# Earlier and reordered weight-unit splits around the two mixers and the first expert, and an uneven share of depthwise taps for the tensor engine

A Trainium2 kernel in raw Bass, reviewed for correctness before it was run.

## The reference

~~~python
import math
import jax, jax.numpy as jnp
from jax import lax
import numpy as np
D_MODEL = 1024
BATCH = 1
SEQ = 256
DEPTH = 2
D_RNN = D_MODEL
RG_HEADS = 4
RG_BLOCK = D_RNN // RG_HEADS
RG_CONV_WIDTH = 4
RG_C = 8.0
D_CONV = D_MODEL
CONV_KERNEL = 31
D_FF = D_MODEL * 7 // 2
N_EXPERTS = 8
TOP_K = 2
D_FF_EXPERT = D_MODEL * 7 // 2
RMS_EPS = 1e-6
LN_EPS = 1e-5
kernel_name = "hybrid_rglru_conformer_moe_trunk"
def rms_norm(x, g):
    x32 = x.astype(jnp.float32)
    y = x32 * lax.rsqrt(jnp.mean(x32 * x32, axis=-1, keepdims=True) + RMS_EPS)
    return (y * g.astype(jnp.float32)).astype(x.dtype)
def layer_norm(x, g, b):
    x32 = x.astype(jnp.float32)
    mu = jnp.mean(x32, axis=-1, keepdims=True)
    xc = x32 - mu
    var = jnp.mean(xc * xc, axis=-1, keepdims=True)
    y = xc * lax.rsqrt(var + LN_EPS) * g.astype(jnp.float32) + b.astype(jnp.float32)
    return y.astype(x.dtype)
def causal_depthwise_conv(x, w, b):
    width, chans = w.shape
    y = lax.conv_general_dilated(
        x, w[:, None, :].astype(x.dtype), window_strides=(1,), padding=[(width - 1, 0)],
        dimension_numbers=("NWC", "WIO", "NWC"), feature_group_count=chans)
    return y + b
def rg_lru(x, gate_a_w, gate_a_b, gate_x_w, gate_x_b, lam):
    bsz, seq, ch = x.shape
    xh = x.reshape(bsz, seq, RG_HEADS, RG_BLOCK)
    r = jax.nn.sigmoid((jnp.einsum("bshi,hij->bshj", xh, gate_a_w) + gate_a_b).astype(jnp.float32))
    i = jax.nn.sigmoid((jnp.einsum("bshi,hij->bshj", xh, gate_x_w) + gate_x_b).astype(jnp.float32))
    r = r.reshape(bsz, seq, ch)
    i = i.reshape(bsz, seq, ch)
    log_a = -RG_C * r * jax.nn.softplus(-lam.astype(jnp.float32))
    a = jnp.exp(log_a)
    mult = jnp.sqrt(-jnp.expm1(2.0 * log_a))
    u = mult * (i * x.astype(jnp.float32))
    def combine(left, right):
        a1, b1 = left
        a2, b2 = right
        return a1 * a2, a2 * b1 + b2
    _, h = lax.associative_scan(combine, (a, u), axis=1)
    return h.astype(x.dtype)
def recurrent_block(h, w_in, conv_w, conv_b, ga_w, ga_b, gx_w, gx_b, lam, w_out):
    proj = jnp.einsum("bsd,dn->bsn", h, w_in)
    y_branch, x_branch = jnp.split(proj, 2, axis=-1)
    y_branch = jax.nn.gelu(y_branch, approximate=True)
    x_branch = causal_depthwise_conv(x_branch, conv_w, conv_b)
    x_branch = rg_lru(x_branch, ga_w, ga_b, gx_w, gx_b, lam)
    return jnp.einsum("bsn,nd->bsd", y_branch * x_branch, w_out)
def conformer_conv_module(h, w_pw1, b_pw1, dw_w, dw_b, ln_g, ln_b, w_pw2, b_pw2):
    u = jnp.einsum("bsd,dn->bsn", h, w_pw1) + b_pw1
    val, gate = jnp.split(u, 2, axis=-1)
    u = val * jax.nn.sigmoid(gate)
    u = causal_depthwise_conv(u, dw_w, dw_b)
    u = layer_norm(u, ln_g, ln_b)
    u = jax.nn.silu(u)
    return jnp.einsum("bsn,nd->bsd", u, w_pw2) + b_pw2
def swiglu(h, w_gate_up, w_down):
    gu = h @ w_gate_up
    g, up = jnp.split(gu, 2, axis=-1)
    return (jax.nn.silu(g) * up) @ w_down
def moe_swiglu(h, router, w_gate_up, w_down):
    bsz, seq, d = h.shape
    hf = h.reshape(bsz * seq, d)
    logits = (hf @ router).astype(jnp.float32)
    vals, idx = lax.top_k(logits, TOP_K)
    weights = jax.nn.softmax(vals, axis=-1)
    gates = jnp.sum(jax.nn.one_hot(idx, N_EXPERTS, dtype=jnp.float32) * weights[..., None], axis=1)
    gates = gates.astype(hf.dtype)
    y = jnp.zeros_like(hf)
    for e in range(N_EXPERTS):
        y = y + gates[:, e:e + 1] * swiglu(hf, w_gate_up[e], w_down[e])
    return y.reshape(bsz, seq, d)
def setup_inputs(seed: int = 0) -> dict:
    key = jax.random.key(seed)
    ks = jax.random.split(key, 32)
    f32 = jnp.float32
    n_even = (DEPTH + 1) // 2
    n_odd = DEPTH // 2
    def nrm(k, shape, fan_in):
        return jax.random.normal(k, shape, f32) * (fan_in ** -0.5)
    def small(k, shape, scale=0.02):
        return jax.random.normal(k, shape, f32) * scale
    u = jax.random.uniform(ks[11], (n_even, D_RNN), f32, minval=0.9, maxval=0.999)
    rec_lambda = jnp.log(u) - jnp.log1p(-u)
    return {
        "x": jax.random.normal(ks[0], (BATCH, SEQ, D_MODEL), f32),
        "norm_mix": 1.0 + small(ks[1], (DEPTH, D_MODEL)),
        "norm_ffn": 1.0 + small(ks[2], (DEPTH, D_MODEL)),
        "norm_out": 1.0 + small(ks[3], (D_MODEL,)),
        "rec_w_in": nrm(ks[4], (n_even, D_MODEL, 2 * D_RNN), D_MODEL),
        "rec_conv_w": nrm(ks[5], (n_even, RG_CONV_WIDTH, D_RNN), RG_CONV_WIDTH),
        "rec_conv_b": small(ks[6], (n_even, D_RNN)),
        "rec_gate_a_w": nrm(ks[7], (n_even, RG_HEADS, RG_BLOCK, RG_BLOCK), RG_BLOCK),
        "rec_gate_a_b": small(ks[8], (n_even, RG_HEADS, RG_BLOCK)),
        "rec_gate_x_w": nrm(ks[9], (n_even, RG_HEADS, RG_BLOCK, RG_BLOCK), RG_BLOCK),
        "rec_gate_x_b": small(ks[10], (n_even, RG_HEADS, RG_BLOCK)),
        "rec_lambda": rec_lambda,
        "rec_w_out": nrm(ks[12], (n_even, D_RNN, D_MODEL), D_RNN),
        "ffn_w_gate_up": nrm(ks[13], (n_even, D_MODEL, 2 * D_FF), D_MODEL),
        "ffn_w_down": nrm(ks[14], (n_even, D_FF, D_MODEL), D_FF),
        "cnv_w_pw1": nrm(ks[15], (n_odd, D_MODEL, 2 * D_CONV), D_MODEL),
        "cnv_b_pw1": small(ks[16], (n_odd, 2 * D_CONV)),
        "cnv_dw_w": nrm(ks[17], (n_odd, CONV_KERNEL, D_CONV), CONV_KERNEL),
        "cnv_dw_b": small(ks[18], (n_odd, D_CONV)),
        "cnv_ln_g": 1.0 + small(ks[19], (n_odd, D_CONV)),
        "cnv_ln_b": small(ks[20], (n_odd, D_CONV)),
        "cnv_w_pw2": nrm(ks[21], (n_odd, D_CONV, D_MODEL), D_CONV),
        "cnv_b_pw2": small(ks[22], (n_odd, D_MODEL)),
        "moe_router": nrm(ks[23], (n_odd, D_MODEL, N_EXPERTS), D_MODEL),
        "moe_w_gate_up": nrm(ks[24], (n_odd, N_EXPERTS, D_MODEL, 2 * D_FF_EXPERT), D_MODEL),
        "moe_w_down": nrm(ks[25], (n_odd, N_EXPERTS, D_FF_EXPERT, D_MODEL), D_FF_EXPERT),
    }
def reference(x, norm_mix, norm_ffn, norm_out, rec_w_in, rec_conv_w, rec_conv_b,
              rec_gate_a_w, rec_gate_a_b, rec_gate_x_w, rec_gate_x_b, rec_lambda, rec_w_out,
              ffn_w_gate_up, ffn_w_down, cnv_w_pw1, cnv_b_pw1, cnv_dw_w, cnv_dw_b,
              cnv_ln_g, cnv_ln_b, cnv_w_pw2, cnv_b_pw2, moe_router, moe_w_gate_up, moe_w_down):
    h = x
    for layer in range(DEPTH):
        j = layer // 2
        if layer % 2 == 0:
            h = h + recurrent_block(rms_norm(h, norm_mix[layer]), rec_w_in[j], rec_conv_w[j],
                                    rec_conv_b[j], rec_gate_a_w[j], rec_gate_a_b[j],
                                    rec_gate_x_w[j], rec_gate_x_b[j], rec_lambda[j], rec_w_out[j])
            h = h + swiglu(rms_norm(h, norm_ffn[layer]), ffn_w_gate_up[j], ffn_w_down[j])
        else:
            h = h + conformer_conv_module(rms_norm(h, norm_mix[layer]), cnv_w_pw1[j], cnv_b_pw1[j],
                                          cnv_dw_w[j], cnv_dw_b[j], cnv_ln_g[j], cnv_ln_b[j],
                                          cnv_w_pw2[j], cnv_b_pw2[j])
            h = h + moe_swiglu(rms_norm(h, norm_ffn[layer]), moe_router[j], moe_w_gate_up[j],
                               moe_w_down[j])
    return rms_norm(h, norm_out)
_drawn_inputs = setup_inputs
def setup_inputs(seed=0):
    import zlib
    import numpy as np
    out = dict(_drawn_inputs(seed))
    spreads = {}
    factors = {'norm_out': 27.07,
     'rec_gate_a_b': 8.0,
     'rec_gate_x_b': 8.0,
     'cnv_ln_b': 2.967,
     'cnv_b_pw1': 3.46,
     'cnv_dw_b': 2.718,
     'cnv_ln_g': 2.818}
    for name, (base, spread) in spreads.items():
        noise = np.random.default_rng([zlib.crc32(name.encode()), seed]).standard_normal(out[name].shape)
        drawn = base * np.exp(spread * noise) if base else spread * noise
        out[name] = __import__('jax').numpy.asarray(drawn.astype(out[name].dtype))
    for name, factor in factors.items():
        out[name] = (out[name] * factor).astype(out[name].dtype)
    return out
~~~

## The kernel before

This version passed the check below.

Parts that the change does not touch are left out, as marked.

~~~python
import concourse.bass as bass
from concourse import mybir
from contextlib import ExitStack
F32 = mybir.dt.float32
F32R = mybir.dt.float32r
I32 = mybir.dt.int32
ACT = mybir.ActivationFunctionType
ALU = mybir.AluOpType
AX = mybir.AxisListType
P = 128
D = 1024
SEQ = 256
TT = SEQ // P
KT = D // P
FF = D * 7 // 2
NC = 512
NB = FF // NC
HEADS = 4
NE = 8
REC_TAPS = 4
DW_TAPS = 31
RMS_EPS = 1e-6
LN_EPS = 1e-5
RAW = 6
PARTS = 3
UNIT = 2048
BLOCK_UNITS = 6
EXPERT_UNITS = NB * BLOCK_UNITS
V_MIX, V_FFN, V_CW, V_CB, V_GA, V_GX, V_LAM = 0, 2, 4, 8, 9, 10, 11
V_PW, V_DW, V_DWB, V_LNG, V_LNB = 12, 14, 45, 46, 47
NV = 48
U_IN = 0
U_GATES = 6
U_Y1 = 8
U_OUT = 10
U_FFN = 14
U_PW1 = U_FFN + EXPERT_UNITS
U_PW2 = U_PW1 + 8
U_MOE = U_PW2 + 4
N_UNITS = U_MOE + NE * EXPERT_UNITS
TURN_BANKS = ((0, 1, 2, 3), (0, 2, 1, 3), (4, 6, 5, 7))
LAST_BANKS = (6, 0)
PE_TAPS = 14
def build(nc, A, out):
    ctx = ExitStack()
    with ctx:
        def sem(name):
            return ctx.enter_context(nc.semaphore(name))
        def sb(name, shape, dt=F32, stack=ctx):
            return stack.enter_context(nc.sbuf_tensor(name, shape, dt))
        raw = sb("raw", [P, RAW, UNIT])
        w_hi = sb("w_hi", [P, PARTS, UNIT], F32R)
        w_lo = sb("w_lo", [P, PARTS, UNIT], F32R)
        res = sb("res", [P, TT, D])
        ident = sb("ident", [P, P])
        colv = sb("colv", [P, KT, NV])
        ss = sb("ss", [P, 2, TT])
        router = sb("router", [P, KT, NE])
# ... lines 59 to 125 left out
        ps = ctx.enter_context(nc.psum_tensor("ps", [P, 8, NC], F32))
# ... lines 127 to 239 left out
        def _(pool):
            nc.gpsimd.memset(ident[:], 0.0).then_inc(pool_step, 1)
            pool.wait_ge(pool_step, 1)
            nc.gpsimd.affine_select(out=ident[:], in_=ident[:], compare_op=ALU.not_equal, fill=1.0, base=0,
# ... lines 244 to 257 left out
            root_of_var(2)
            nc.gpsimd.memset(upad[:, :, 0:DW_TAPS - 1], 0.0).then_inc(consts, 1)
            nc.gpsimd.memset(mean_w[:], 1.0 / D).then_inc(consts, 1)
            pool.wait_ge(lnv_ready, 1)
# ... lines 262 to 275 left out
        def _(act):
# ... lines 277 to 283 left out
            def split_hi(base, rounds=0):
                slot_n, part = base % RAW, base % PARTS
                act.wait_ge(unit_landed[slot_n], 16 * (base // RAW + 1) + 16 * rounds)
                if base >= PARTS:
                    act.wait_ge(units_used, base - (PARTS - 1) + RAW * rounds)
                nc.scalar.activation(w_hi[:, part, :], raw[:, slot_n, :], ACT.Copy).then_inc(hi_ready, 1)
            def half_squares(c, keep):
                for t in range(TT):
# ... lines 292 to 301 left out
            def norm_hi(n, vrow):
                act.wait_ge(colv_ready, 1)
                for k in range(KT):
                    act.wait_ge(norm_t, 4 * n + k // 2 + 1)
                    nc.scalar.activation(xt_hi[:, k, :], ps[:, TURN_BANKS[n][k // 2], (k % 2) * SEQ:(k % 2 + 1) * SEQ], ACT.Copy,
                                         scale=colv[:, k, vrow:vrow + 1]).then_inc(xt_hi_ready, 1)
            norm_square(0, normed)
            split_hi(0)
# ... lines 310 to 314 left out
            def x_evac(g):
                act.wait_ge(units_used, 2 * g + 2)
                b = 4 - 4 * g
                nc.scalar.activation(xpad[:, 4 * g:4 * g + 4, REC_TAPS - 1:], ps[:, b:b + 4, 0:SEQ], ACT.Copy).then_inc(x_out, 1)
            def xc_round(g):
                act.wait_ge(conv_done, g + 1)
                nc.scalar.activation(xc_hi[:, 4 * g:4 * g + 4, :], xc[:, 4 * g:4 * g + 4, :], ACT.Copy).then_inc(xc_hi_r, 1)
            def y_evac(g, used):
                act.wait_ge(units_used, used)
                b = 4 - 4 * g
                nc.scalar.activation(yb[:, 4 * g:4 * g + 4, :], ps[:, b:b + 4, 0:SEQ], ACT.Gelu_apprx_tanh).then_inc(y_out, 1)
            def gate_evac(g, dst, bank, vrow, ready):
                for k in range(4 * g, 4 * g + 4):
                    nc.scalar.activation(dst[:, k, :], ps[:, bank + k // 2, (k % 2) * SEQ:(k % 2 + 1) * SEQ], ACT.Sigmoid,
                                         bias=colv[:, k, vrow:vrow + 1]).then_inc(ready, 1)
            x_evac(0)
            split_hi(4), split_hi(5)
# ... lines 332 to 341 left out
            split_hi(9)
            act.wait_ge(units_used, U_GATES + 2)
            gate_evac(0, ig, 4, V_GX, i_out)
            gate_evac(1, ig, 4, V_GX, i_out)
            split_hi(10)
            act.wait_ge(lam_ready, 1)
            act.wait_ge(r_out, KT)
            for g in range(2):
                s = slice(4 * g, 4 * g + 4)
                for k in range(4 * g, 4 * g + 4):
                    nc.scalar.activation(rtmp[:, k, :], rg[:, k, :], ACT.Exp, scale=sp[:, 0, k:k + 1]).then_inc(decay_ready, 1)
                if g == 1:
                    act.wait_ge(z_ready, 1)
                    nc.scalar.activation(xc_hi[:, 0:4, :], yb[:, 0:4, :], ACT.Copy).then_inc(z_hi_r, 1)
                    split_hi(11)
                for k in range(4 * g, 4 * g + 4):
                    nc.scalar.activation(rg[:, k, :], rg[:, k, :], ACT.Tanh, scale=sp[:, 7, k:k + 1]).then_inc(tau_ready, 1)
                act.wait_ge(tau_ready, 4 * g + 4)
                nc.scalar.activation(root[:, s, :], rg[:, s, :], ACT.Sqrt).then_inc(root_ready, 1)
            y_evac(1, U_Y1 + 2)
            split_hi(12)
            act.wait_ge(z_ready, 2)
            nc.scalar.activation(xc_hi[:, 4:8, :], yb[:, 4:8, :], ACT.Copy).then_inc(z_hi_r, 1)
            split_hi(13)
            split_hi(14), split_hi(15)
            norm_hi(1, V_FFN)
            norm_square(1, normed_f)
            split_hi(16)
            def silu_gates(j, gate_done):
                act.wait_ge(units_used, gate_done)
                for t in range(TT):
                    nc.scalar.activation(sil[:, t, :], ps[:, 2 * t, :], ACT.Silu, scale=rstd[:, t:t + 1]).then_inc(f_sil, 1)
            def round_hidden(j):
                for t in range(TT):
                    act.wait_ge(f_t, TT * j + t + 1)
                    nc.scalar.activation(ht_hi[:, t, :, :], ps[:, 2 * t + 1, :].rearrange("p (q n) -> p q n", q=4),
                                         ACT.Copy).then_inc(f_hthi, 1)
            split_hi(U_FFN + 3)
            act.wait_ge(rstd_ready, 2)
            silu_gates(0, U_FFN + 2)
            with act.Fori(1, NB) as j:
                first = U_FFN - 2
                for k in range(3):
                    split_hi(first + k, j)
                round_hidden(j - 1)
                split_hi(first + 3, j), split_hi(first + 4, j)
                silu_gates(j, first + 2 + RAW * j)
                split_hi(first + 5, j)
            split_hi(U_PW1 - 2), split_hi(U_PW1 - 1)
            round_hidden(NB - 1)
            split_hi(U_PW1), split_hi(U_PW1 + 1)
            norm_square(2, normed_c)
            split_hi(U_PW1 + 2)
            act.dma_start(bias_row[:, :], A["cnv_b_pw2"][0:1, :].broadcast_to([P, D])).then_inc(late_landed, 16)
            norm_hi(2, V_MIX + 1)
            split_hi(U_PW1 + 3)
            for g in range(2):
                act.wait_ge(units_used, U_PW1 + 4 * g + 2)
                for i in range(4):
                    if g:
                        act.wait_ge(c_u, i + 1)
                    nc.scalar.activation(sig[:, i, :], ps[:, i, 0:SEQ], ACT.Sigmoid,
                                         bias=colv[:, 4 * g + i, V_PW + 1:V_PW + 2]).then_inc(c_sig, 1)
                for u in range(U_PW1 + 4 + 4 * g, U_PW1 + 8 + 4 * g - g):
                    split_hi(u)
            for k in range(KT):
                for i in range(PE_TAPS):
                    n = k * PE_TAPS + i
                    if n >= 4:
                        act.wait_ge(diag_used, n - 3)
                    nc.scalar.activation(diag[:, n % 4, :], ident[:], ACT.Copy,
                                         scale=colv[:, k, V_DW + i:V_DW + i + 1]).then_inc(diag_ready, 1)
            for g in range(2):
                s = slice(4 * g, 4 * g + 4)
                act.wait_ge(centred, g + 1)
                nc.scalar.activation(sq[:, s, :], dw[:, s, :], ACT.Square).then_inc(sq_ready, 1)
            for k in range(KT):
                act.wait_ge(ln_done, k // 2 + 1)
                nc.scalar.activation(act_c[:, k, :], sq[:, k, :], ACT.Silu, scale=colv[:, k, V_LNG:V_LNG + 1],
                                     bias=colv[:, k, V_LNB:V_LNB + 1]).then_inc(silu_c, 1)
                if k % 4 == 3:
                    g = k // 4
                    s = slice(4 * g, 4 * g + 4)
                    act.wait_ge(silu_c, k + 1)
                    nc.scalar.activation(z_hi[:, s, :], act_c[:, s, :], ACT.Copy).then_inc(cz_hi, 1)
            split_hi(U_PW2 + 3)
            act.wait_ge(res_ready, 5)
            half_squares(0, normed_f)
            act.wait_ge(units_used, U_MOE)
            act.dma_start(grow[:, :], A["norm_ffn"][1:2, :].broadcast_to([P, D])).then_inc(late_landed, 16)
            for b in range(4):
                if b == 2:
                    act.wait_ge(res_ready, 6)
                    half_squares(1, normed_f)
                act.wait_ge(xr_t, b + 1)
                nc.scalar.activation(routed_t[:, b, :], ps[:, 4 + b, :], ACT.Copy).then_inc(xr_out, 1)
            act.wait_ge(xs_ready, 1)
            nc.scalar.activation(xs_hi[:, 0, :], normed_f[:, 0, :], ACT.Copy).then_inc(xs_hi_r, 1)
            act.wait_ge(logits_t, 1)
            nc.scalar.activation(logit_rows[:, :], ps[0:NE, 0, 0:SEQ], ACT.Copy).then_inc(logit_rows_r, 1)
            act.wait_ge(xs_ready, 2)
            nc.scalar.activation(xs_hi[:, 1, :], normed_f[:, 1, :], ACT.Copy).then_inc(xs_hi_r, 1)
            act.wait_ge(lmax_r, 1)
            nc.scalar.activation(gate[:, :, :], gate[:, :, :], ACT.Exp).then_inc(exp_l, 1)
            def expert_pass(p, first):
                n0, s0 = p * NE, p * NE * NB
                y0, a0 = p * (NE + 1), p * TT * (NE + 1)
                def tokens_in(n, between=None):
                    if not isinstance(n, int) or n > 0:
                        act.wait_ge(units_used, RAW * (NB * n - 1) + first + 2)
                    for h in range(2):
                        if h and between is not None:
                            split_hi(between)
                        act.wait_ge(gathered, 2 * n + h + 1 + 2 * p * (NE + 1))
                        nc.scalar.activation(xe_hi[:, 4 * h:4 * h + 4, :].rearrange("p k n -> p (k n)"),
                                             ps[:, 6 + h, :], ACT.Copy).then_inc(xe_hi_r, 1)
                def silu(s, gate_done):
                    act.wait_ge(units_used, gate_done)
                    if not isinstance(s, int) or s > 0:
                        act.wait_ge(m_hid, s0 + s)
                    nc.scalar.activation(sil[:, 0, :], ps[:, 0, :], ACT.Silu).then_inc(m_sil, 1)
                def round_hidden(s):
                    act.wait_ge(m_t, s0 + 1 + s)
                    nc.scalar.activation(ht_hi[:, 0, :, :].rearrange("p q n -> p (q n)"), ps[:, 2, :],
                                         ACT.Copy).then_inc(m_hthi, 1)
                def round_output(e, used):
                    act.wait_ge(units_used, used)
                    nc.scalar.activation(ye_hi[:, :], ps[:, 4:6, :].rearrange("p b n -> p (b n)"), ACT.Copy).then_inc(ye_hi_r, 1)
                def keep_place(e, scattered_before):
                    if scattered_before is not None:
                        act.wait_ge(scattered, scattered_before)
                    act.wait_ge(pick_t, e + 1 + p * (NE + 1))
                    nc.scalar.activation(place_e[:, :, :].rearrange("p t n -> p (t n)"), ps[:, 3, 0:TT * P],
                                         ACT.Copy).then_inc(place_r, 1)
                def step(e, j, output_of_last=False, skip=0):
                    s = NB * e + j
                    for k in range(skip, 2):
                        split_hi(first - 2 + k, s)
                    if output_of_last:
                        round_output(e - 1, first - 2 + RAW * s)
                    for k in (2, 3):
                        split_hi(first - 2 + k, s)
                    silu(s, first + RAW * s)
                    round_hidden(s - 1)
                    for k in (4, 5):
                        split_hi(first - 2 + k, s)
                split_hi(first), split_hi(first + 1)
                tokens_in(0, between=first + 2)
                split_hi(first + 3), split_hi(first + 4)
                silu(0, first + 2)
                split_hi(first + 5)
                step(0, 1, skip=2)
                keep_place(0, None)
                with act.Fori(2, NB) as j:
                    step(0, j)
                tokens_in(1)
                with act.Fori(1, NE) as e:
                    step(e, 0)
                    step(e, 1, output_of_last=True)
                    keep_place(e, a0 + TT * e)
                    with act.Fori(2, NB) as j:
                        step(e, j)
                    tokens_in(e + 1)
                last = first + NE * EXPERT_UNITS - 2
                split_hi(last)
                round_hidden(NE * NB - 1)
                split_hi(last + 1)
                for c in range(2):
                    act.wait_ge(units_used, last + 1 + c)
                    nc.scalar.activation(ye_hi[:, c * NC:(c + 1) * NC], ps[:, 4 + c, :], ACT.Copy).then_inc(ye_hi_r, 1)
            expert_pass(0, U_MOE)
            act.wait_ge(most_r, 1)
            crowd = act.value_load(most[0:1, 0:1], min_val=0, max_val=SEQ)
# ... lines 515 to 521 left out
        def _(dve):
# ... lines 523 to 527 left out
            def split_lo(base, rounds=0):
                slot_n, part = base % RAW, base % PARTS
                dve.wait_ge(hi_ready, base + 1 + RAW * rounds)
                nc.vector.tensor_tensor(w_lo[:, part, :], raw[:, slot_n, :], w_hi[:, part, :].bitcast(F32),
# ... lines 532 to 551 left out
            dve.wait_ge(vec_t, 1)
            nc.vector.tensor_copy(colv[:, :, :].rearrange("p k v -> p (k v)"), ps[:, 7, 0:KT * NV]).then_inc(colv_ready, 1)
            norm_scale(0, normed)
            split_lo(0)
# ... lines 556 to 558 left out
            link(nc.vector.tensor_scalar(sp[:, 0, :], colv[:, :, V_LAM], -1.0, None, ALU.mult))
            nc.vector.tensor_tensor(sp[:, 0, :], sp[:, 0, :], colv[:, :, V_LAM], ALU.min).then_inc(lam_neg, 1)
            split_lo(2), split_lo(3)
            def conv4(g):
# ... lines 563 to 591 left out
            ex, y, y2, acc = sp[:, 1, :], sp[:, 2, :], sp[:, 3, :], sp[:, 4, :]
            link(nc.vector.tensor_scalar(y2, ex, 2.0, None, ALU.add))
            link(nc.vector.reciprocal(acc, y2))
            link(nc.vector.tensor_tensor(y, ex, acc, ALU.mult))
            link(nc.vector.tensor_tensor(y2, y, y, ALU.mult))
            link(nc.vector.memset(acc, 1.0 / 19))
            for n in range(17, 0, -2):
                link(nc.vector.tensor_tensor(acc, acc, y2, ALU.mult))
                link(nc.vector.tensor_scalar(acc, acc, 1.0 / n, None, ALU.add))
            link(nc.vector.tensor_tensor(acc, acc, y, ALU.mult))
            link(nc.vector.tensor_scalar(sp[:, 5, :], colv[:, :, V_LAM], -1.0, 0.0, ALU.mult, ALU.max))
            link(nc.vector.scalar_tensor_tensor(out=sp[:, 6, :], in0=acc, scalar=2.0, in1=sp[:, 5, :],
                                                op0=ALU.mult, op1=ALU.add))
            nc.vector.tensor_scalar(sp[:, 7, :], sp[:, 6, :], 4.0, None, ALU.mult)
            nc.vector.tensor_scalar(sp[:, 0, :], sp[:, 6, :], -8.0, None, ALU.mult).then_inc(lam_ready, 1)
            split_lo(9), split_lo(10)
            for g in range(2):
                s = slice(4 * g, 4 * g + 4)
                dve.wait_ge(decay_ready, 4 * g + 4)
                dve.wait_ge(gated, g + 1)
                link(nc.vector.scalar_tensor_tensor(out=ig[:, s, :], in0=rtmp[:, s, :], scalar=1.0, in1=ig[:, s, :],
                                                    op0=ALU.add, op1=ALU.mult))
                dve.wait_ge(root_ready, g + 1)
                link(nc.vector.tensor_tensor(root[:, s, :], root[:, s, :], ig[:, s, :], ALU.mult))
                for k in range(4 * g, 4 * g + 4):
                    ins = nc.vector.tensor_tensor_scan(rg[:, k, :], rtmp[:, k, :], root[:, k, :], 0.0, ALU.mult, ALU.add)
                link(ins)
                dve.wait_ge(y_out, g + 1)
                nc.vector.tensor_tensor(yb[:, s, :], yb[:, s, :], rg[:, s, :], ALU.mult).then_inc(z_ready, 1)
                dve.wait_ge(z_hi_r, g + 1)
                nc.vector.tensor_tensor(xc_lo[:, s, :], yb[:, s, :], xc_hi[:, s, :].bitcast(F32), ALU.subtract).then_inc(z_lo_r, 1)
                split_lo(11 + g)
            split_lo(13), split_lo(14), split_lo(15)
            def add_residual(used, bank):
                for c in range(2):
                    dve.wait_ge(units_used, used - 1 + c)
                    for t in range(TT):
                        s = slice(c * NC, (c + 1) * NC)
                        ins = nc.vector.tensor_tensor(res[:, t, s], res[:, t, s], ps[:, bank + 2 * t + c, :], ALU.add)
                    ins.then_inc(res_ready, 1)
            add_residual(U_FFN, 4)
            norm_lo(1, V_FFN)
            mean_square(1)
            split_lo(16)
            dve.wait_ge(router_landed, 16)
            for e in range(NE):
                ins = nc.vector.tensor_tensor(router[:, :, e], router[:, :, e], colv[:, :, V_FFN + 1], ALU.mult)
            ins.then_inc(router_ready, 1)
            def hidden_block(j, up_done):
# ... lines 641 to 653 left out
            with dve.Fori(1, NB) as j:
                first = U_FFN - 2
                split_lo(first, j), split_lo(first + 1, j)
                hidden_block(j - 1, first + RAW * j)
                split_lo(first + 2, j)
                rest_hidden(j - 1)
                for k in range(3, 6):
                    split_lo(first + k, j)
            split_lo(U_PW1 - 2), split_lo(U_PW1 - 1)
            hidden_block(NB - 1, U_PW1 - 2)
            rest_hidden(NB - 1)
            split_lo(U_PW1)
            add_residual(U_PW1, 4)
            norm_scale(2, normed_c)
            split_lo(U_PW1 + 1)
            norm_lo(2, V_MIX + 1)
            for i in range(2, 6):
                split_lo(U_PW1 + i)
            def glu(g):
                dve.wait_ge(units_used, U_PW1 + 4 * g + 4)
                for i in range(4):
                    k = 4 * g + i
                    dve.wait_ge(c_sig, k + 1)
                    nc.vector.scalar_tensor_tensor(
                        out=upad[:, k, DW_TAPS - 1:], in0=ps[:, 4 + i, 0:SEQ],
                        scalar=colv[:, k, V_PW:V_PW + 1], in1=sig[:, i, :], op0=ALU.add, op1=ALU.mult).then_inc(c_u, 1)
            def taps(g, count):
                for tap in count:
                    for k in range(4 * g, 4 * g + 4):
                        src = upad[:, k, tap:tap + SEQ]
                        w = colv[:, k, V_DW + tap:V_DW + tap + 1]
                        if tap == DW_TAPS - 1:
                            ins = nc.vector.tensor_scalar(dw[:, k, :], src, w, colv[:, k, V_DWB:V_DWB + 1], ALU.mult, ALU.add)
                        else:
                            ins = nc.vector.scalar_tensor_tensor(out=dw[:, k, :], in0=src, scalar=w, in1=dw[:, k, :],
                                                                 op0=ALU.mult, op1=ALU.add)
                    link(ins)
            def join_taps(g):
                for k in range(4 * g, 4 * g + 4):
                    dve.wait_ge(diag_used, (k + 1) * PE_TAPS)
                    nc.vector.tensor_tensor(dw[:, k, :], dw[:, k, :], ps[:, k % 4, 0:SEQ], ALU.add).then_inc(dw_done, 1)
            mine = list(range(DW_TAPS - 1, PE_TAPS - 1, -1))
            glu(0)
            dve.wait_ge(consts, 5)
            dve.wait_ge(c_u, 4)
            taps(0, mine[:1])
            split_lo(U_PW1 + 6)
            taps(0, mine[1:4])
            split_lo(U_PW1 + 7)
            taps(0, mine[4:8])
            glu(1)
            dve.wait_ge(c_u, KT)
            for u in range(U_PW2, U_PW2 + 3):
                split_lo(u)
            taps(0, mine[8:])
            join_taps(0)
            taps(1, mine)
            join_taps(1)
            dve.wait_ge(mean_t, 1)
            for g in range(2):
                s = slice(4 * g, 4 * g + 4)
                nc.vector.tensor_tensor(dw[:, s, :], dw[:, s, :], ps[:, 4:5, 0:SEQ].broadcast_to([P, 4, SEQ]),
                                        ALU.subtract).then_inc(centred, 1)
            for g in range(2):
                dve.wait_ge(sq_ready, g + 1)
                nc.vector.tensor_reduce(sq_sum[:, g, :], sq[:, 4 * g:4 * g + 4, :].rearrange("p k n -> p n k"),
                                        AX.X, ALU.add).then_inc(sq_sum_ready, 1)
            dve.wait_ge(var_t, 1)
            nc.vector.tensor_scalar(ln_var[:], ps[:, 5, 0:TT], LN_EPS, None, ALU.add).then_inc(lnv_ready, 1)
            dve.wait_ge(lnr_ready, 1)
            for t in range(TT):
                ins = nc.vector.tensor_scalar(spread[:, t, :], ident[:], ln_rstd[:, t:t + 1], float(D), ALU.mult, ALU.mult)
            ins.then_inc(spread_r, 1)
            dve.wait_ge(lnb_t, 1)
            for k in range(0, KT, 2):
                s = slice(k, k + 2)
                nc.vector.tensor_tensor(sq[:, s, :], dw[:, s, :], ps[:, 6:7, 0:SEQ].broadcast_to([P, 2, SEQ]),
                                        ALU.mult).then_inc(ln_done, 1)
            for g in range(2):
                s = slice(4 * g, 4 * g + 4)
                dve.wait_ge(cz_hi, g + 1)
                nc.vector.tensor_tensor(z_lo[:, s, :], act_c[:, s, :], z_hi[:, s, :].bitcast(F32), ALU.subtract).then_inc(cz_lo, 1)
            split_lo(U_PW2 + 3)
            dve.wait_ge(late_landed, 16)
            for t in range(TT):
                ins = nc.vector.tensor_tensor(res[:, t, :], res[:, t, :], bias_row[:, :], ALU.add)
            link(ins)
            add_residual(U_MOE, 0)
            mean_square(3)
            dve.wait_ge(rstd_ready, 4)
            dve.wait_ge(late_landed, 32)
            for t in range(TT):
                nc.vector.scalar_tensor_tensor(out=normed_f[:, t, :], in0=res[:, t, :], scalar=rstd[:, t:t + 1],
                                               in1=grow[:, :], op0=ALU.mult, op1=ALU.mult).then_inc(xs_ready, 1)
            def rest_tokens(t):
                dve.wait_ge(xs_hi_r, t + 1)
                nc.vector.tensor_tensor(xs_lo[:, t, :], normed_f[:, t, :], xs_hi[:, t, :].bitcast(F32), ALU.subtract).then_inc(xs_lo_r, 1)
            rest_tokens(0)
            dve.wait_ge(consts, 9)
            dve.wait_ge(logits_t, 2)
            for t in range(TT):
                ins = nc.vector.tensor_scalar(logit[:, t, :], ps[:, 1, t * NE:(t + 1) * NE], rstd[:, t:t + 1], None, ALU.mult)
            link(ins)
            for t in range(TT):
# ... lines 758 to 768 left out
            link(nc.vector.tensor_reduce(rank[:, :, :].rearrange("p t e -> p (t e)"),
                                         cmp_gt[:, :, :, :].rearrange("p t a b -> p (t a) b"), AX.X, ALU.add))
            nc.vector.tensor_scalar(chosen[:, :, :], rank[:, :, :], 1.5, None, ALU.is_lt).then_inc(ranked, 1)
            link(nc.vector.tensor_reduce(small[:, 0:TT], logit[:, :, :], AX.X, ALU.max))
            nc.vector.tensor_tensor(gate[:, :, :], logit[:, :, :], small[:, 0:TT].unsqueeze(2).broadcast_to([P, TT, NE]),
# ... lines 774 to 776 left out
            dve.wait_ge(counted, 1)
            link(nc.vector.tensor_scalar(slot[:, :, 0:NE], ps[:, 6, 0:TT * NE].rearrange("p (t e) -> p t e", t=TT), 1.0, None, ALU.add))
            link(nc.vector.tensor_tensor(slot[:, :, 0:NE], slot[:, :, 0:NE], chosen[:, :, :], ALU.mult))
            link(nc.vector.tensor_scalar(slot[:, :, 0:NE], slot[:, :, 0:NE], 1.0, None, ALU.subtract))
            def softmax():
                dve.wait_ge(exp_l, 1)
# ... lines 783 to 790 left out
            def expert_pass(p, first):
                n0, s0 = p * NE, p * NE * NB
                y0, a0 = p * (NE + 1), p * TT * (NE + 1)
                def make_pick(n):
# ... lines 795 to 799 left out
                    ins.then_inc(pick_r, 1)
                def tokens_in(n, between=None):
                    for h in range(2):
                        if h and between is not None:
                            split_lo(between)
                        dve.wait_ge(xe_hi_r, 2 * n + h + 1 + 2 * p * (NE + 1))
                        nc.vector.tensor_tensor(xe_lo[:, 4 * h:4 * h + 4, :].rearrange("p k n -> p (k n)"), ps[:, 6 + h, :],
# ... lines 807 to 833 left out
                    if output_of_last:
                        add_output(e - 1, 0)
                    split_lo(first + 1, s)
                    rest_hidden(s - 1)
                    for k in (4, 5):
                        split_lo(first - 2 + k, s)
                    hidden(s, first + 2 + RAW * s)
                    if output_of_last:
                        add_output(e - 1, 1)
                make_pick(0)
                if p == 0:
                    softmax()
                split_lo(first)
                tokens_in(0, between=first + 1)
                for k in range(2, 6):
                    split_lo(first + k)
                hidden(0, first + 4)
                step(0, 1, skip=2)
                make_pick(1)
                with dve.Fori(2, NB) as j:
                    step(0, j)
                tokens_in(1)
                with dve.Fori(1, NE) as e:
                    step(e, 0)
                    step(e, 1, output_of_last=True)
                    make_pick(e + 1)
                    with dve.Fori(2, NB) as j:
                        step(e, j)
                    tokens_in(e + 1)
                last = first + NE * EXPERT_UNITS - 2
                split_lo(last)
# ... lines 865 to 870 left out
                for c in range(2):
                    s = slice(c * NC, (c + 1) * NC)
                    for t in range(TT):
                        dve.wait_ge(scattered, a0 + TT * (NE - 1 + c) + t + 1)
                        nc.vector.scalar_tensor_tensor(
                            out=res[:, t, s], in0=ps[:, LAST_BANKS[t] + c, :], scalar=gate[:, t, NE - 1:NE],
                            in1=res[:, t, s], op0=ALU.mult, op1=ALU.add).then_inc(added, 1)
            expert_pass(0, U_MOE)
            dve.wait_ge(most_r, 1)
            crowd = dve.value_load(most[0:1, 0:1], min_val=0, max_val=SEQ)
# ... lines 881 to 890 left out
        def _(pe):
# ... lines 892 to 896 left out
            def turn_tokens(src, ready, count, banks, done):
                for k in range(KT):
# ... lines 899 to 903 left out
                    if k % 2:
                        ins.then_inc(done, 1)
            def channel_major(u0, banks, xt, fresh=None):
                for kh in range(2):
                    if fresh is not None:
# ... lines 909 to 918 left out
                    ins.then_inc(units_used, 1)
            def token_major(u0, zt, bank, ready):
                for kh in range(2):
                    pe.wait_ge(ready, kh + 1)
                    for c in range(2):
# ... lines 924 to 932 left out
                        ins.then_inc(units_used, 1)
            def keep_clock(count, bank):
                for _ in range(count):
                    nc.tensor.matmul(ps[:, bank, :], xt_hi[:, 0, 0:P], xt_hi[:, 0:2, :].rearrange("p k n -> p (k n)"),
# ... lines 937 to 980 left out
            def ffn_project(side, base, rounds=0, fresh=False):
                for kh in range(2):
# ... lines 983 to 991 left out
                    ins.then_inc(units_used, 1)
                    if side == 0 and kh == 0 and not fresh:
                        ffn_turn(rounds - 1)
            def ffn_turn(j):
# ... lines 996 to 998 left out
            def ffn_down(j, base, rounds=0, first=False):
                for c in range(2):
                    pe.wait_ge(lo_ready, base + c + 1 + RAW * rounds)
                    for t in range(TT):
                        if c == 0:
                            pe.wait_ge(f_htlo, TT * j + t + 1)
                        for k in range(4):
                            ins = project(ps[:, 4 + 2 * t + c, :], (ht_hi[:, t, k, :], ht_lo[:, t, k, :]), (base + c) % PARTS, k,
                                          start=(first and k == 0), stop=False, loose=True)
                    ins.then_inc(units_used, 1)
            def ffn_step(j, first=False):
# ... lines 1010 to 1018 left out
            ffn_turn(NB - 1)
            ffn_down(NB - 1, U_PW1 - 2)
            keep_clock(16, 0)
            turn_tokens(normed_c, normed_ready, 2, TURN_BANKS[2], norm_t)
            for g in range(2):
                if g:
                    pe.wait_ge(c_sig, 4)
                channel_major(U_PW1 + 4 * g, 0, xt, fresh=None if g else 2 * KT)
                if g:
                    pe.wait_ge(c_u, 4)
                channel_major(U_PW1 + 4 * g + 2, 4, xt)
            pe.wait_ge(consts, 5)
            pe.wait_ge(c_sig, KT)
            for k in range(KT):
                pe.wait_ge(c_u, k + 1)
                if k >= 4:
                    pe.wait_ge(dw_done, k - 3)
                for i in range(PE_TAPS):
                    n = k * PE_TAPS + i
                    pe.wait_ge(diag_ready, n + 1)
                    nc.tensor.matmul(ps[:, k % 4, 0:SEQ], diag[:, n % 4, :], upad[:, k, i:i + SEQ],
                                     start=(i == 0), stop=(i == PE_TAPS - 1)).then_inc(diag_used, 1)
            for k in range(KT):
                if k == 4:
                    keep_clock(12, 7)
                pe.wait_ge(dw_done, k + 1)
                ins = nc.tensor.matmul(ps[:, 4, 0:SEQ], mean_w[:], dw[:, k, :], start=(k == 0), stop=(k == KT - 1))
            ins.then_inc(mean_t, 1)
            keep_clock(18, 7)
            pe.wait_ge(sq_sum_ready, 2)
            for t in range(TT):
                for g in range(2):
                    ins = nc.tensor.matmul(ps[:, 5, t:t + 1], sq_sum[:, g, t * P:(t + 1) * P], mean_w[:, 0:1],
                                           start=(g == 0), stop=(g == 1))
# ... lines 1053 to 1058 left out
            keep_clock(20, 7)
            token_major(U_PW2, (z_hi, z_lo), 0, cz_lo)
            turn_tokens(res, res_ready, 4, range(4, 8), xr_t)
            pe.wait_ge(router_ready, 1)
# ... lines 1063 to 1068 left out
            for t in range(TT):
                ins = nc.tensor.transpose(ps[:, 1, t * NE:(t + 1) * NE], logit_rows[:, t * P:(t + 1) * P], ident[0:NE, 0:NE])
            ins.then_inc(logits_t, 1)
            keep_clock(12, 3)
# ... lines 1073 to 1079 left out
            def expert_pass(p, first):
                n0, s0 = p * NE, p * NE * NB
                y0, a0 = p * (NE + 1), p * TT * (NE + 1)
                def weights(base, rounds=0):
                    pe.wait_ge(lo_ready, base + 1 + RAW * rounds)
                    return base % PARTS
                def gate_or_up(bank, base, rounds=0, tokens=None):
                    for kh in range(2):
                        if tokens is not None:
# ... lines 1089 to 1106 left out
                def gather(n):
# ... lines 1108 to 1118 left out
                    ins.then_inc(pick_t, 1)
                def scatter_half(t, c, bank):
                    for part, y in enumerate((ye_hi, ye_lo)):
                        ins = nc.tensor.matmul(ps[:, bank + c, :], place_e[:, t, :], y[:, c * NC:(c + 1) * NC],
# ... lines 1123 to 1182 left out
_VECTORS = ["norm_mix", "norm_ffn", "rec_conv_w", "rec_conv_b", "rec_gate_a_b", "rec_gate_x_b", "rec_lambda",
            "cnv_b_pw1", "cnv_dw_w", "cnv_dw_b", "cnv_ln_g", "cnv_ln_b"]
_INS = ["x", "norm_ffn", "norm_out", "rec_w_in", "rec_gate_a_w", "rec_gate_x_w", "rec_w_out", "ffn_w_gate_up",
        "ffn_w_down", "cnv_w_pw1", "cnv_w_pw2", "cnv_b_pw2", "moe_router", "moe_w_gate_up", "moe_w_down"]
def kernel(**inputs):
# ... lines 1188 to 1194 left out
    for name, a in laid.items():
        a = np.ascontiguousarray(a)
        arrays[f"in_{name}"] = a
        aps[name] = nc.dram_tensor(f"in_{name}", a.shape, F32, kind="ExternalInput").ap()
    out = nc.dram_tensor("out", (1, SEQ, D), F32, kind="ExternalOutput").ap()
# ... lines 1200 to 1203 left out
~~~

## The change

The change moves several hi/lo weight splits to points where the scalar and vector engines would otherwise wait. Units 11 and 12 are split during the recurrence, the second pair of the first pointwise weight after the normalised activations, and the first two expert units before the residual or between its halves, ahead of the router work. It also gives the tensor engine 15 instead of 14 depthwise taps for the second half of the channels, so the vector engine runs one tap fewer there. `PE_TAP_LIST` replaces the multiplication that used to number the diagonals.

~~~diff
--- before.py
+++ after.py
@@ -39,9 +39,10 @@
 U_MOE = U_PW2 + 4
 N_UNITS = U_MOE + NE * EXPERT_UNITS
 TURN_BANKS = ((0, 1, 2, 3), (0, 2, 1, 3), (4, 6, 5, 7))
 LAST_BANKS = (6, 0)
-PE_TAPS = 14
+PE_TAPS = (14, 15)
+PE_TAP_LIST = [(k, i) for k in range(KT) for i in range(PE_TAPS[k // 4])]
 def build(nc, A, out):
     ctx = ExitStack()
     with ctx:
         def sem(name):
@@ -350,17 +351,17 @@
                 s = slice(4 * g, 4 * g + 4)
                 for k in range(4 * g, 4 * g + 4):
                     nc.scalar.activation(rtmp[:, k, :], rg[:, k, :], ACT.Exp, scale=sp[:, 0, k:k + 1]).then_inc(decay_ready, 1)
                 if g == 1:
+                    split_hi(11)
                     act.wait_ge(z_ready, 1)
                     nc.scalar.activation(xc_hi[:, 0:4, :], yb[:, 0:4, :], ACT.Copy).then_inc(z_hi_r, 1)
-                    split_hi(11)
+                    split_hi(12)
                 for k in range(4 * g, 4 * g + 4):
                     nc.scalar.activation(rg[:, k, :], rg[:, k, :], ACT.Tanh, scale=sp[:, 7, k:k + 1]).then_inc(tau_ready, 1)
                 act.wait_ge(tau_ready, 4 * g + 4)
                 nc.scalar.activation(root[:, s, :], rg[:, s, :], ACT.Sqrt).then_inc(root_ready, 1)
             y_evac(1, U_Y1 + 2)
-            split_hi(12)
             act.wait_ge(z_ready, 2)
             nc.scalar.activation(xc_hi[:, 4:8, :], yb[:, 4:8, :], ACT.Copy).then_inc(z_hi_r, 1)
             split_hi(13)
             split_hi(14), split_hi(15)
@@ -390,28 +391,27 @@
             split_hi(U_PW1 - 2), split_hi(U_PW1 - 1)
             round_hidden(NB - 1)
             split_hi(U_PW1), split_hi(U_PW1 + 1)
             norm_square(2, normed_c)
-            split_hi(U_PW1 + 2)
             act.dma_start(bias_row[:, :], A["cnv_b_pw2"][0:1, :].broadcast_to([P, D])).then_inc(late_landed, 16)
             norm_hi(2, V_MIX + 1)
-            split_hi(U_PW1 + 3)
+            split_hi(U_PW1 + 2), split_hi(U_PW1 + 3)
             for g in range(2):
                 act.wait_ge(units_used, U_PW1 + 4 * g + 2)
                 for i in range(4):
                     if g:
                         act.wait_ge(c_u, i + 1)
                     nc.scalar.activation(sig[:, i, :], ps[:, i, 0:SEQ], ACT.Sigmoid,
                                          bias=colv[:, 4 * g + i, V_PW + 1:V_PW + 2]).then_inc(c_sig, 1)
-                for u in range(U_PW1 + 4 + 4 * g, U_PW1 + 8 + 4 * g - g):
+                for u in range(U_PW1 + 4 + 4 * g, U_PW1 + 8 + 2 * g):
                     split_hi(u)
-            for k in range(KT):
-                for i in range(PE_TAPS):
-                    n = k * PE_TAPS + i
-                    if n >= 4:
-                        act.wait_ge(diag_used, n - 3)
-                    nc.scalar.activation(diag[:, n % 4, :], ident[:], ACT.Copy,
-                                         scale=colv[:, k, V_DW + i:V_DW + i + 1]).then_inc(diag_ready, 1)
+            for n, (k, i) in enumerate(PE_TAP_LIST):
+                if n == 4:
+                    split_hi(U_PW2 + 2)
+                if n >= 4:
+                    act.wait_ge(diag_used, n - 3)
+                nc.scalar.activation(diag[:, n % 4, :], ident[:], ACT.Copy,
+                                     scale=colv[:, k, V_DW + i:V_DW + i + 1]).then_inc(diag_ready, 1)
             for g in range(2):
                 s = slice(4 * g, 4 * g + 4)
                 act.wait_ge(centred, g + 1)
                 nc.scalar.activation(sq[:, s, :], dw[:, s, :], ACT.Square).then_inc(sq_ready, 1)
@@ -424,8 +424,9 @@
                     s = slice(4 * g, 4 * g + 4)
                     act.wait_ge(silu_c, k + 1)
                     nc.scalar.activation(z_hi[:, s, :], act_c[:, s, :], ACT.Copy).then_inc(cz_hi, 1)
             split_hi(U_PW2 + 3)
+            split_hi(U_MOE), split_hi(U_MOE + 1)
             act.wait_ge(res_ready, 5)
             half_squares(0, normed_f)
             act.wait_ge(units_used, U_MOE)
             act.dma_start(grow[:, :], A["norm_ffn"][1:2, :].broadcast_to([P, D])).then_inc(late_landed, 16)
@@ -445,14 +446,12 @@
             nc.scalar.activation(gate[:, :, :], gate[:, :, :], ACT.Exp).then_inc(exp_l, 1)
             def expert_pass(p, first):
                 n0, s0 = p * NE, p * NE * NB
                 y0, a0 = p * (NE + 1), p * TT * (NE + 1)
-                def tokens_in(n, between=None):
+                def tokens_in(n):
                     if not isinstance(n, int) or n > 0:
                         act.wait_ge(units_used, RAW * (NB * n - 1) + first + 2)
                     for h in range(2):
-                        if h and between is not None:
-                            split_hi(between)
                         act.wait_ge(gathered, 2 * n + h + 1 + 2 * p * (NE + 1))
                         nc.scalar.activation(xe_hi[:, 4 * h:4 * h + 4, :].rearrange("p k n -> p (k n)"),
                                              ps[:, 6 + h, :], ACT.Copy).then_inc(xe_hi_r, 1)
                 def silu(s, gate_done):
@@ -484,10 +483,11 @@
                     silu(s, first + RAW * s)
                     round_hidden(s - 1)
                     for k in (4, 5):
                         split_hi(first - 2 + k, s)
-                split_hi(first), split_hi(first + 1)
-                tokens_in(0, between=first + 2)
+                for k in range(0 if p else 2, PARTS):
+                    split_hi(first + k)
+                tokens_in(0)
                 split_hi(first + 3), split_hi(first + 4)
                 silu(0, first + 2)
                 split_hi(first + 5)
                 step(0, 1, skip=2)
@@ -619,12 +619,15 @@
                 dve.wait_ge(y_out, g + 1)
                 nc.vector.tensor_tensor(yb[:, s, :], yb[:, s, :], rg[:, s, :], ALU.mult).then_inc(z_ready, 1)
                 dve.wait_ge(z_hi_r, g + 1)
                 nc.vector.tensor_tensor(xc_lo[:, s, :], yb[:, s, :], xc_hi[:, s, :].bitcast(F32), ALU.subtract).then_inc(z_lo_r, 1)
-                split_lo(11 + g)
+                if g == 0:
+                    split_lo(11), split_lo(12)
             split_lo(13), split_lo(14), split_lo(15)
-            def add_residual(used, bank):
+            def add_residual(used, bank, between=None):
                 for c in range(2):
+                    if c and between is not None:
+                        split_lo(between)
                     dve.wait_ge(units_used, used - 1 + c)
                     for t in range(TT):
                         s = slice(c * NC, (c + 1) * NC)
                         ins = nc.vector.tensor_tensor(res[:, t, s], res[:, t, s], ps[:, bank + 2 * t + c, :], ALU.add)
@@ -664,11 +667,10 @@
             rest_hidden(NB - 1)
             split_lo(U_PW1)
             add_residual(U_PW1, 4)
             norm_scale(2, normed_c)
-            split_lo(U_PW1 + 1)
             norm_lo(2, V_MIX + 1)
-            for i in range(2, 6):
+            for i in range(1, 6):
                 split_lo(U_PW1 + i)
             def glu(g):
                 dve.wait_ge(units_used, U_PW1 + 4 * g + 4)
                 for i in range(4):
@@ -689,11 +691,11 @@
                                                                  op0=ALU.mult, op1=ALU.add)
                     link(ins)
             def join_taps(g):
                 for k in range(4 * g, 4 * g + 4):
-                    dve.wait_ge(diag_used, (k + 1) * PE_TAPS)
+                    dve.wait_ge(diag_used, sum(PE_TAPS[n // 4] for n in range(k + 1)))
                     nc.vector.tensor_tensor(dw[:, k, :], dw[:, k, :], ps[:, k % 4, 0:SEQ], ALU.add).then_inc(dw_done, 1)
-            mine = list(range(DW_TAPS - 1, PE_TAPS - 1, -1))
+            mine, mine_1 = ([*range(DW_TAPS - 1, PE_TAPS[g] - 1, -1)] for g in range(2))
             glu(0)
             dve.wait_ge(consts, 5)
             dve.wait_ge(c_u, 4)
             taps(0, mine[:1])
@@ -706,9 +708,9 @@
             for u in range(U_PW2, U_PW2 + 3):
                 split_lo(u)
             taps(0, mine[8:])
             join_taps(0)
-            taps(1, mine)
+            taps(1, mine_1)
             join_taps(1)
             dve.wait_ge(mean_t, 1)
             for g in range(2):
                 s = slice(4 * g, 4 * g + 4)
@@ -737,9 +739,10 @@
             dve.wait_ge(late_landed, 16)
             for t in range(TT):
                 ins = nc.vector.tensor_tensor(res[:, t, :], res[:, t, :], bias_row[:, :], ALU.add)
             link(ins)
-            add_residual(U_MOE, 0)
+            split_lo(U_MOE)
+            add_residual(U_MOE, 0, between=U_MOE + 1)
             mean_square(3)
             dve.wait_ge(rstd_ready, 4)
             dve.wait_ge(late_landed, 32)
             for t in range(TT):
@@ -842,11 +845,12 @@
                         add_output(e - 1, 1)
                 make_pick(0)
                 if p == 0:
                     softmax()
-                split_lo(first)
-                tokens_in(0, between=first + 1)
-                for k in range(2, 6):
+                for k in range(0 if p else 2, 2):
+                    split_lo(first + k)
+                tokens_in(0, between=first + 2)
+                for k in range(3, 6):
                     split_lo(first + k)
                 hidden(0, first + 4)
                 step(0, 1, skip=2)
                 make_pick(1)
@@ -1032,13 +1036,13 @@
             for k in range(KT):
                 pe.wait_ge(c_u, k + 1)
                 if k >= 4:
                     pe.wait_ge(dw_done, k - 3)
-                for i in range(PE_TAPS):
-                    n = k * PE_TAPS + i
+                for i in range(PE_TAPS[k // 4]):
+                    n = PE_TAP_LIST.index((k, i))
                     pe.wait_ge(diag_ready, n + 1)
                     nc.tensor.matmul(ps[:, k % 4, 0:SEQ], diag[:, n % 4, :], upad[:, k, i:i + SEQ],
-                                     start=(i == 0), stop=(i == PE_TAPS - 1)).then_inc(diag_used, 1)
+                                     start=(i == 0), stop=(i == PE_TAPS[k // 4] - 1)).then_inc(diag_used, 1)
             for k in range(KT):
                 if k == 4:
                     keep_clock(12, 7)
                 pe.wait_ge(dw_done, k + 1)
~~~

## The check

The check is the build for the chip, then a run in the instruction-level simulator with its race detector on. The run must end, and the outputs must be finite and agree with the reference within bounds. The ways it can end:

A. it passes
B. a data race: two accesses to the same memory (SBUF, PSUM or DRAM) that nothing orders, a PSUM bank conflict among them
C. a semaphore race: a wait that different increments can meet, or an increment or clear that is not ordered with a wait and can change what the wait sees
D. deadlock or hang: instructions wait on each other for ever, whether the build finds the cycle, the simulator stops, or the run times out
E. NaN or inf turns up in an output or on the way
F. wrong values: finite, but they differ from the reference by more than the check allows
G. a read of memory that was never written or still holds another tile's data, or an access out of bounds
H. the build refuses the kernel: no space, an operand or instruction that the hardware rules do not allow, or a check of the builder such as low-precision accumulation
I. the chip stops the program with an error

## The review, before the run

The main hazard is the split protocol. `split_hi(u)` waits for `units_used >= u-2`, `split_lo(u)` waits for `hi_ready >= u+1`, and the tensor engine waits for `lo_ready >= u+1`. All three are plain counters, so each engine must split units in strict order, and no moved wait may close a cycle. U_PW1 = 56, U_PW2 = 64, U_MOE = 68.

**Order of splits.**
- ScalarE now runs 10, 11, 12, 13..., then 56, 57, 58, 59, 60–63, 64, 65, 66 (at `n == 4`), 67, 68, 69, 70 and on.
- VectorE runs 9, 10, 11, 12 (both at `g == 0`), 13..., then 56, 57–61, 62, 63, 64–66, 67, 68, 69, 70 (`between`), 71–73.
- No unit is skipped or done twice. For `p == 1`, `range(0 if p else 2, ...)` restores the first two units on both engines.

**Units 11 and 12.** `split_hi(12)` needs `units_used >= 10`, so units 8 and 9 must be done. Their low parts come from `split_lo(9)` and earlier, all before the VectorE loop. Their banks 0–3 need the r gates evacuated, and ScalarE has already waited on `r_out`. VectorE's `split_lo(12)` at g = 0 waits only for ScalarE's split after the first `z_hi_r`. No cycle.

**Units 57–59.**
- `norm_hi(2)` overwrites `xt_hi` without the earlier `units_used >= 56` wait. It still waits on `norm_t`, which in-order PE transposes raise after the FFN matmuls and `keep_clock(16, 0)`.
- The `bias_row` DMA also loses that wait. The preceding `norm_square(2, normed_c)` follows the residual, whose `add_residual(U_PW1, 4)` waited for `units_used` 56.
- Unit 56 needs only `split_lo(56)` and the tokens. `norm_lo(2)` does not depend on `split_lo(57)`.

**Unit 66.** It needs `units_used >= 64`. Unit 63 depends on `split_lo(63)`, which precedes `glu(1)`. The four diagonals written before it go to fresh `diag` slots. PE can use them after unit 63, so neither side waits on the other.

**Taps.** The list has 4·14 + 4·15 = 116 entries.
- Diagonal n overwrites n-4 after `diag_used >= n-3`.
- `join_taps` waits for 14, 28, 42, 56, 71, 86, 101, 116, which are the prefix sums.
- VectorE takes taps 30..14 for the first half and 30..15 for the second. PE takes 0..13 and 0..14, so every tap is used once.
- `mine_1` still begins with tap 30, which initialises `dw`. `stop` follows the new count.
- Bank `k % 4` is reused only after `dw_done >= k-3`.

**Units 68–70.**
- `split_hi(68)` and `split_hi(69)` need 66 and 67 used units. Both precede ScalarE's `res_ready` wait.
- `split_lo(69)` sits between the residual halves and needs only unit 66, which needs `cz_lo` 2 and `split_lo(66)`. Unit 67's low part is made before the bias addition.
- `split_hi(70)` needs 68, already awaited before the `grow` DMA.
- In a second pass, `first+2` needs all previous units, which the last `ye_hi` copies already awaited.
- Bank 1 (logits) and bank 6 (counts) are read before `make_pick`, whose output feeds the gather, so losing the old position of `split_lo(first)` should expose nothing.

**Slots and numerics.** Part `u % 3` is reused only after unit u-3 is consumed. Raw slots are used in the same order. The tap change reorders fp32 sums.

The place that deserves least trust is the reuse of memory in the hidden allocations, chiefly `diag` slots 0–3, which are now written before the wait for unit 63. If `diag` shared bytes with `xt_lo` that would be a race, but the two have no visible reason to overlap. A hidden use of integer `PE_TAPS` would stop the build.

A 90%, B 3%, C 1%, D 3%, E 0.3%, F 1.2%, G 0.5%, H 0.9%, I 0.1%.

Forecast: A

## The result

The version passed the check.

## Why

The passing run decides the result. The explanation below comes from the code. U_PW1 is 56, U_PW2 is 64 and U_MOE is 68.

**Split order.** `hi_ready`, `lo_ready` and `units_used` are plain counts, so every unit must be split in number order. Both engines keep that order after the moves. `for k in range(0 if p else 2, PARTS)` and its vector twin drop only what was already split for `p == 0`. Splitting 68 and 69 twice would have shifted every later count.

**Units 11 and 12.** `split_hi(12)` waits for `units_used` 10, so units 8 and 9 must be done. Their low parts precede the vector engine's recurrence loop. Unit 12 still runs late enough, because `token_major` waits `pe.wait_ge(ready, kh + 1)`.

**Units 58 and 59.** `split_hi(59)` needs unit 56 consumed, and unit 56 needs tokens from `norm_hi(2, V_MIX + 1)`. The new line stands after `norm_hi`. Placed before it, the scalar engine would wait for a unit whose input it had yet to write. The `xt_hi` overwrite is held by `norm_t`, which comes from transposes that follow `ffn_down` and `keep_clock` in order.

**Unit 66.** At `n == 4` it waits for unit 63. That unit needs `split_lo(U_PW1 + 7)`, which comes before `glu(1)`. The four earlier diagonals fill four different slots.

**Taps.** The list has 4·14 + 4·15 = 116 entries. `join_taps` waits for 14, 28, 42, 56, 71, 86, 101 and 116.
- Had it kept `(k + 1) * 14`, k = 4 would have waited for 70, and nothing would have kept it from reading its bank before the last matmul of its group was done.
- Had the second half kept `mine`, tap 14 would have been added by both engines.

The matmul's `stop` uses the new count, and `pe.wait_ge(dw_done, k - 3)` still guards bank `k % 4`.

**Units 68 and 69.** The vector engine now runs `split_lo(U_MOE)` before the residual and unit 69 between its halves. In scalar code order, `split_hi(U_MOE), split_hi(U_MOE + 1)` stand before `act.wait_ge(res_ready, 5)`. They need 66 and 67 used units, and neither needs the residual.

Had the scalar splits stayed in `expert_pass`, the scalar engine would have stood at `res_ready` 5. The vector engine, ahead of the addition that raises it, would have waited for `hi_ready` 69. Neither could move.

**Earlier `lo_ready` for unit 68.** The tensor engine no longer waits for a low part made after `softmax()`. The low tokens made in `tokens_in(0, between=first + 2)` still follow softmax in vector order, and the product needs them; the wait for them is taken to be in `gate_or_up`, whose body is left out.

**Not settled.** No timing is shown, so the gain in speed is not run. Whether the input made the kernel enter the second expert pass is not shown. The waits inside `norm_square`, `channel_major` and `gate_or_up`, and the call of `token_major` for units 10 to 13, are inferred from their use, and so is the placement of `diag` relative to `xt_lo`. The clean race check speaks for the last on the path that ran.

## On a chip

The moves and the tap count rely on semaphores raised by the producing instructions and on bank `k % 4` being handed over through `diag_used` and `dw_done`. The Trainium skill, "PSUM — Partial Sum Buffer", says a bank collision on the chip raises an error and can return wrong data, so those same waits matter on the chip too. No chip run is shown, so the effect on time and the agreement of the fp32 products on hardware stay open (not run).

## The review in hindsight

The forecast was right. What decided it was listing the split sequence of each engine, unit by unit. Each new wait was then traced to its producer, above all "Both precede ScalarE's `res_ready` wait." The prefix sums 14 to 116 closed the tap change.

One step could have said more: "Bank 1 (logits) and bank 6 (counts) are read before `make_pick`, whose output feeds the gather". It is right for the two banks it names. For `p == 0`, `softmax()` runs after `make_pick(0)`, so the pick does not order it. The old `split_lo(first)` stood after softmax and held back the first gate matmul. What is left to hold it is that `tokens_in` follows softmax on the vector engine, a line the review could have cited. Whether that matmul shares any memory with softmax cannot be seen, because most of the softmax body is left out.

The named weak spot, `diag` against `xt_lo`, was a fair question. The run raised no race there.

## What to carry to other kernels

When work that feeds a counting semaphore is moved, write out the new order on every engine that raises or waits for it, and move the producer ahead of any wait on its own engine that is met only after the moved consumer has run. When a wait moves or goes, look for what it guarded by accident and name the wait that still orders it. When a per-group constant becomes uneven, replace every product that numbers work across groups (slot index, wait target) with a prefix sum, and use the group's own count for the stop flag and the other engine's share.
